# A change to a kernel

A Trainium2 kernel in raw Bass. Each change is traced through the code before it is run; then its result is given, and at the end why.

## The inputs

From the reference program:

~~~python
D_MODEL = 1024
BATCH = 1
SEQ = 512
DEPTH = 1
DEC_BATCH = 8
DEC_SEQ = 4
PAST_LEN = 256
PAGE_SIZE = 128
HEAD_DIM = 64
NSA_HEADS = D_MODEL // 128
NSA_KV_HEADS = 2
DSA_HEADS = D_MODEL // 128
DSA_KV_HEADS = 2
N_NSA_KV = 6
CMP_BLOCK = 32
CMP_STRIDE = 16
CMP_HIDDEN = 2 * HEAD_DIM
SEL_BLOCK = 64
N_SEL = 16
WINDOW = 512
IDX_HEADS = 4
IDX_DIM = 64
DSA_TOPK_MAX = 256
ROPE_THETA = 10000.0
Q_BLOCK = 128
EPS = 1e-6
NEG = -1e30
FORCED_SCORE = 1e4
IN_WIDTHS = (
    NSA_HEADS * HEAD_DIM,
    N_NSA_KV * NSA_KV_HEADS * HEAD_DIM,
    NSA_HEADS * 3,
    NSA_HEADS * HEAD_DIM,
    DSA_HEADS * HEAD_DIM,
    2 * DSA_KV_HEADS * HEAD_DIM,
    IDX_HEADS * IDX_DIM,
    IDX_DIM,
    IDX_HEADS,
    DSA_HEADS * HEAD_DIM,
    2 * D_MODEL,
)
IN_TOTAL = sum(IN_WIDTHS)
kernel_name = 'nsa_dsa_gated_hybrid_step'
_drawn_inputs = setup_inputs
def setup_inputs(seed: int = 0) -> dict:
    key = jax.random.key(seed)
    ks = jax.random.split(key, 20)
    f32 = jnp.float32
    n_pages = PAST_LEN // PAGE_SIZE
    n_used = DEC_BATCH * n_pages
    n_pool = n_used + (n_used + 3) // 4
    wb = min(WINDOW, PAST_LEN)
    width = NSA_HEADS * HEAD_DIM
    def nrm(k, shape, s=1.0):
        return jax.random.normal(k, shape, f32) * s
    page_table = jax.random.permutation(ks[0], n_pool)[:n_used].reshape(DEC_BATCH, n_pages).astype(jnp.int32)
    return {
        'x_prompt': nrm(ks[1], (BATCH, SEQ, D_MODEL)),
        'x_sample': nrm(ks[2], (DEC_BATCH, DEC_SEQ, D_MODEL)),
        'cache_nsa_kv': nrm(ks[3], (DEPTH, n_pool, PAGE_SIZE, 4, NSA_KV_HEADS, HEAD_DIM)),
        'cache_dsa_kv': nrm(ks[4], (DEPTH, n_pool, PAGE_SIZE, 2, DSA_KV_HEADS, HEAD_DIM)),
        'cache_dsa_idx_k': nrm(ks[5], (DEPTH, n_pool, PAGE_SIZE, IDX_DIM)),
        'state_nsa_win_kv': nrm(ks[6], (DEPTH, DEC_BATCH, wb, 2, NSA_KV_HEADS, HEAD_DIM)),
        'page_table': page_table,
        'c_prompt': nrm(ks[7], (BATCH, D_MODEL)),
        'c_sample': nrm(ks[8], (DEC_BATCH, D_MODEL)),
        'norm_g': 1.0 + nrm(ks[9], (DEPTH, D_MODEL), 0.02),
        'w_ada': nrm(ks[10], (DEPTH, D_MODEL, 3 * D_MODEL), 0.5 * D_MODEL ** -0.5),
        'b_ada': nrm(ks[11], (DEPTH, 3 * D_MODEL), 0.01),
        'w_in': nrm(ks[12], (DEPTH, D_MODEL, IN_TOTAL), D_MODEL ** -0.5),
        'cmp_pe': nrm(ks[13], (DEPTH, 2, CMP_BLOCK, HEAD_DIM), 0.1),
        'cmp_w1': nrm(ks[14], (DEPTH, 2, CMP_BLOCK * HEAD_DIM, CMP_HIDDEN), (CMP_BLOCK * HEAD_DIM) ** -0.5),
        'cmp_w2': nrm(ks[15], (DEPTH, 2, CMP_HIDDEN, HEAD_DIM), CMP_HIDDEN ** -0.5),
        'w_up_nsa': nrm(ks[16], (DEPTH, width, D_MODEL), width ** -0.5),
        'w_up_dsa': nrm(ks[17], (DEPTH, DSA_HEADS * HEAD_DIM, D_MODEL), (DSA_HEADS * HEAD_DIM) ** -0.5),
        'w_out': nrm(ks[18], (DEPTH, D_MODEL, D_MODEL), D_MODEL ** -0.5),
        'final_g': 1.0 + nrm(ks[19], (D_MODEL,), 0.02),
    }
def setup_inputs(seed=0):
    import zlib
    import numpy as np
    out = dict(_drawn_inputs(seed))
    spreads = {}
    factors = {'cache_nsa_kv': 4.409,
     'cache_dsa_kv': 2.688,
     'cache_dsa_idx_k': 3.016,
     'norm_g': 2.921,
     'b_ada': 4.218,
     'cmp_pe': 8.0,
     'cmp_w1': 3.86,
     'cmp_w2': 3.099,
     'final_g': 2.84}
    for name, (base, spread) in spreads.items():
        noise = np.random.default_rng([zlib.crc32(name.encode()), seed]).standard_normal(out[name].shape)
        drawn = base * np.exp(spread * noise) if base else spread * noise
        out[name] = jnp.asarray(drawn.astype(out[name].dtype))
    for name, factor in factors.items():
        out[name] = (out[name] * factor).astype(out[name].dtype)
    return out
~~~

## The kernel

This version passes the check below. Parts that the changes do not touch are left out, as marked.

~~~python
import math
from contextlib import ExitStack
import concourse.bass as bass
from concourse import mybir
F32 = mybir.dt.float32
F32R = mybir.dt.float32r
I32 = mybir.dt.int32
ALU = mybir.AluOpType
ACT = mybir.ActivationFunctionType
AX = mybir.AxisListType
P = 128
D = 1024
KT = D // P
# ... lines 14 to 20 left out
NT = 5
# ... lines 22 to 43 left out
CMP, SLC, WIN, DSA = range(4)
PLAIN, ROT, DSAQ = range(3)
# ... lines 46 to 48 left out
BY_SEVEN = [i for i, x in enumerate(JOBS) if x[0] in ("mn", "md")]
OPERANDS = [(0, 0, 0), (0, 1, 0), (0, 0, 2), (1, 0, 1), (0, 0, 4), (0, 1, 3), (1, 1, 0)]
PIECES = [7 if i in BY_SEVEN else 2 if k in ("un", "ud") else 4 for i, (k, _) in enumerate(JOBS)]
FIRST = [sum(PIECES[:i]) for i in range(len(JOBS) + 1)]
def loads_of(job):
    return 1 if JOBS[job][0] in ("un", "ud") else 2
def pieces_of_load(job, e):
# ... lines 56 to 96 stand in the diff
NSA_UNITS = [((SLC, 3),), ((WIN, 3),), CMP, ((SLC, 2), (WIN, 0)), ((WIN, 2), (SLC, 0)), ((SLC, 1), (WIN, 1))]
DSA_UNITS = [((DSA, 3),), ((DSA, 2), (DSA, 0)), ((DSA, 1),)]
def _plan_units():
    units = []
    for T in range(2):
        for j in (2 * T, 2 * T + 1):
            units.extend(("C", CMP, j) if x == CMP else ("P", x, j) for x in NSA_UNITS)
            if j % 2:
                units.insert(len(units) - 1, ("K", SLC, T))
        units += [("S", CMP, T), ("K", WIN, T), ("S", SLC, T), ("S", WIN, T)]
    units.insert(3, ("T", DSA))
    for j in range(4):
        units.extend(("P", x, j) for x in DSA_UNITS)
# ... lines 110 to 114 left out
def pieces_of(u):
    return [(*x, sum(P * (t + 1) for _, t in u[1][:k])) for k, x in enumerate(u[1])]
def columns(u):
    return sum(P * (t + 1) for _, t in u[1])
# ... lines 119 to 125 left out
ORD = [sum(REAL[:i]) for i in range(len(UNITS) + 1)]
AT = [sum(1 + (u[0] not in "CS") for u in UNITS[:i]) for i in range(len(UNITS) + 1)]
SIG = [sum(1 + (u[0] == "P") for u in UNITS[:i]) for i in range(len(UNITS) + 1)]
TURNS = [sum({"P": 2, "C": 2, "S": 1}.get(u[0], 0) for u in UNITS[:i]) for i in range(len(UNITS) + 1)]
LAST_OF = {owner(u): i for i, u in enumerate(UNITS) if REAL[i]}
FIRST_OF = {w: min(i for i, u in enumerate(UNITS) if REAL[i] and owner(u) == w) for w in LAST_OF}
# ... lines 132 to 135 left out
LOADS = []
def _plan_loads():
    def weights(job):
        LOADS.extend(("w", job, e) for e in range(loads_of(job)))
    for c, e in ((0, 0), (2, 0), (1, 1), (3, 1)):
# ... lines 141 to 150 stand in the diff
    for job in range(7, len(JOBS)):
        weights(job)
_plan_loads()
TILES = (4, 0, 1, 2, 3)
SAMPLED = [i for i, x in enumerate(JOBS) if x[0] in "Ty"]
SAMPLES_AT = {SAMPLED[-2]: (1, 3)}
SLOTS = 2
CHUNKS = (0, 2, 1, 3)
FIRST_SLOTS, N_FIRST = 4, 10
THIRD_SLOT = 8
MOD_BANK = {0: 5, 2: 6, 1: 4, 3: 5}
# ... lines 162 to 168 stand in the diff
    if LOADS[i][:2] == ("w", 0):
        return FIRST_SLOTS + LOADS[i][2]
    if i < N_FIRST:
        return ADA_SLOT[LOADS[i][1]][LOADS[i][2]]
    if LOADS[i][0] == "w" and LOADS[i][1] >= BY_SEVEN[0]:
        if JOBS[LOADS[i][1]][0] in ("un", "ud"):
            return 1
        return 0 if LOADS[i][2] else THIRD_SLOT
    return i % SLOTS
def before_in_slot(i):
    return max((k for k in range(i) if slot(k) == slot(i)), default=None)
LOAD_AT = {key: i for i, key in enumerate(LOADS)}
N_DMAS = {"w": 1, "ada": 1, "cmpw": 1, "kv": 8}
def dmas_of(key):
    if key[0] == "w" and JOBS[key[1]][0] in ("un", "ud", "z"):
        return 2
    if key[0] == "kv" and key[1] == WIN:
# ... lines 186 to 189 left out
    at = 0
# ... lines 191 to 245 left out
def build(nc, a, o):
    ctx = ExitStack()
    with ctx:
# ... lines 249 to 265 left out
        grow = sb("gate_rows", [P, 2, 3])
# ... lines 267 to 339 left out
        mod = stg[:, 2, 0:2048]
        rb_all = rope_b[:, :, :].rearrange("p a n -> p (a n)")
        c_raw = relu_d[:, :, :].rearrange("p a n -> p (a n)")
        ring = stage + [qT[q][:, :, :].rearrange("p j n -> p (j n)") for q in (PLAIN, ROT)]
        ring += [V_all[:, :, :, :].rearrange("p b t n -> p (b t n)"), score[:, :, :].rearrange("p t n -> p (t n)")]
        ring += [cached[:, :], qT[DSAQ][:, :, :].rearrange("p j n -> p (j n)"), tab[:, 512:2560]]
# ... lines 346 to 349 left out
        iqz = qT[DSAQ][0:HD, 0:2, :].rearrange("p j n -> p (j n)")
        iqa = qT[DSAQ][0:HD, 2, 0:P]
# ... lines 352 to 394 left out
        def arrived(eng, key):
            i = LOAD_AT[key]
            eng.wait_ge(loaded[slot(i)], 16 * sum(dmas_of(LOADS[k]) for k in range(i + 1) if slot(k) == slot(i)))
        def staged(key):
            if key[:2] == ("w", LAST):
                return w_last[:, key[2], :]
            return ring[slot(LOAD_AT[key])]
        def stg_quarters(buf):
            return stg[:, buf, 4 * 512:4 * 512 + P]
        def sample_parts(job, w):
# ... lines 405 to 408 left out
            if job in (J_NQ, J_DQ):
                pairs = w.rearrange("p (g j d) -> p j g d", g=2, j=4)
                return [(j, 0, pairs[:, j]) for j in range(4)]
# ... lines 412 to 415 left out
        def act_tiles(job, t):
            return 5 * sum(ACT_READS[:job]) + (place(t) + 1 if ACT_READS[job] else 0)
        def place(t):
            return TILES.index(t)
        def aux_wait(eng, kind, n):
            i = AUX_AT[(kind, n)]
# ... lines 422 to 428 stand in the diff
        POOL_SPLITS = FIRST[G0] + 2
        GA, GV = [0], [0]
        for kind, _ in G_JOBS:
            tiles = NT if kind == "y" else 4
            GA.append(GA[-1] + tiles * (G_EVAC[kind] == "a"))
            GV.append(GV[-1] + tiles * (G_EVAC[kind] == "v"))
# ... lines 435 to 439 left out
        def g_signals(g):
            return sum({"y": 3, "un": 2, "ud": 2}.get(k, 0) for k, _ in G_JOBS[:g])
        def tile_ready(eng, job, t):
            g = job - G0
# ... lines 444 to 461 left out
        def part(x, b):
# ... lines 463 to 472 left out
        def w_part(which, n, w):
            if n >= FIRST[LAST]:
                at = 1024 * (n - FIRST[LAST])
                return hT[which][:, :, :].rearrange("p k n -> p (k n)")[:, at:at + 1024]
            return whl[which][n % 2][:, :, :].rearrange("p k n -> p (k n)")[:, 0:2 * w]
# ... lines 478 to 481 left out
        def by_seven_before(n):
            return sum(piece(m)[0][1] in BY_SEVEN for m in range(n))
        def of_h(which, half, tokens):
            return hT[which][:, 4 * half:4 * half + 4, 272 * tokens:272 * tokens + 272]
        def of_whole(i):
            return whole[:, i, :].rearrange("p (k n) -> p k n", k=4)
        def sum_of_h(which, i):
            return sumsT[which][:, i] if i < 3 else of_h(which, 0, 1)
# ... lines 490 to 496 left out
        def split_views(n, which):
            key, half, w = piece(n)
            kind = JOBS[key[1]][0]
            dst, hi = w_part(which, n, w), w_part(0, n, w)
# ... lines 501 to 517 left out
        def before_evac(job):
            if job >= LAST - 1:
                return range(FIRST[job] + 2, FIRST[-1]) if job < LAST else ()
            if job == 0:
                return (FIRST[1],)
            return range(FIRST[job] + 2, FIRST[job + 1] + 1)
        def after_evac(job):
            return range(FIRST[job + 1] + 1, FIRST[job + 1] + 2) if job < LAST - 1 else ()
        def moves(kind, n, src, copy):
            if kind == "qi":
                return copy(qTi[:, n, 0:SEQ], src[:, :])
            if kind == "ki":
# ... lines 530 to 533 left out
            if kind == "kn":
                return copy(knew[n][:, :], src[:, 0:NS])
            if kind == "cmpT":
# ... lines 537 to 542 left out
            if kind == "ikT":
# ... lines 544 to 546 left out
            if kind == "qs":
# ... lines 548 to 551 left out
            if kind == "raw":
# ... lines 553 to 558 left out
            if kind == "ck":
# ... lines 560 to 562 left out
            if kind == "cvp":
                copy(cvD[0:NCP, 0:HD], src[0:NCP, 0:HD])
                return copy(cvD[32:32 + NCP, HD:P], src[32:32 + NCP, HD:P])
            assert kind == "cvs"
            return copy(cvS[0:NCS, 4 * n:4 * n + 4, :], src[0:NCS, :].rearrange("p (s c) -> p s c", s=4))
        DOTS = [x[2] for x in AUX if x[1] == "dots"]
# ... lines 569 to 572 left out
        def _(sp):
# ... lines 574 to 583 left out
            def cached_rows(step):
# ... lines 585 to 587 left out
                else:
                    sp.wait_ge(aux_done, AUX_AT[("ikT", 3) if step == 1 else ("raw", (0, 3))] + 1)
# ... lines 590 to 600 left out
            for i, key in enumerate(LOADS):
# ... lines 602 to 609 left out
                elif former is not None:
# ... lines 611 to 617 left out
                    elif old[0] == "cmpw":
                        sp.wait_ge(aux_done, AUX_AT[("hid", old[1])] + 1)
                    elif old[1] >= 4:
                        sp.wait_ge(aux_done, AUX_AT[("mod", old[1:])] + 1)
# ... lines 622 to 685 left out
        def _(pool):
# ... lines 687 to 712 left out
            for job in range(6):
# ... lines 714 to 721 left out
                for t in TILES:
# ... lines 723 to 729 left out
                    pool.tensor_tensor(dst, dst, rb, ALU.add).then_inc(roped, 1)
# ... lines 731 to 749 left out
            for u, unit in enumerate(UNITS):
# ... lines 751 to 755 left out
                if kind == "P":
                    m = len(b)
                    for g in range(2):
                        for k, (br, t, c0) in enumerate(pieces_of(unit)):
# ... lines 760 to 769 left out
                else:
                    n = NCS if b == CMP else NKS
                    pool.tensor_scalar(prob[:, u % 4, 0, 0:n], prob[:, u % 4, 0, 0:n], s[:, 8:9],
                                       1.0 if b == DSA else grow[:, j, b:b + 1], ALU.mult, ALU.mult)\
# ... lines 774 to 780 left out
        def _(pe):
            mm = pe.matmul
            def three(out, left, right, first, last, **kw):
                mm(out, left[0], right[0], start=first, stop=False, skip_group_check=True)
# ... lines 785 to 797 left out
            def modulation(c, e, out, alone):
                if e == 0 and alone:
                    bias(c, out)
                arrived(pe, ("ada", c, e))
                w = staged(("ada", c, e))[:, :].rearrange("p (k n) -> p k n", k=4)
# ... lines 803 to 818 left out
            def turn_mod(w, half):
# ... lines 820 to 822 left out
                for k in range(4 * half, 4 * half + 4):
                    last = mm(bank[7][:, 16 * (w * KT + k):16 * (w * KT + k) + 9],
                              mod[:, D * w + P * k:D * w + P * k + P], tb("gsel"), start=True, stop=True)
# ... lines 826 to 871 left out
            def samples(job, e):
                left = hS
                if JOBS[job] == ("y", 0):
                    left = mS
                    pe.wait_ge(mT_lo, 4 * e + 4)
                    if not e:
                        g_read(pe, job - G0 - 1, 2)
                        g_read(pe, job - G0 - 2, 2)
                elif JOBS[job] == ("y", 1):
                    left = mS
                    if not e:
                        g_read(pe, job - G0 - 1, place(4))
# ... lines 884 to 897 left out
            def token_major(job, left):
                for n in range(FIRST[job], FIRST[job + 1]):
# ... lines 900 to 908 left out
                    for t in range(4):
                        if q == 0 and job < G0:
                            pe.wait_ge(t_dve, NT * (job - 1) + place(t) + 1)
                        if q == 0 and JOBS[job] == ("y", 0):
                            g_read(pe, job - G0 - 1, t // 2)
                            g_read(pe, job - G0 - 2, t // 2)
                        for i in range(2):
                            k = 2 * q + i
                            last = three(bank[t][:, 0:w], [x[:, k, P * t:P * t + P] for x in left],
                                         [w_part(x, n, w)[:, i * w:i * w + w] for x in range(2)],
                                         q == 0 and i == 0, final and i == 1)
# ... lines 920 to 927 stand in the diff
                job, w = LAST, 512
                samples(job, 0)
                samples(job, 1)
                for t in range(4):
                    g_read(pe, job - G0 - 1, place(t))
# ... lines 933 to 954 left out
            def by_seven(job):
                g = job - G0
                n, at = FIRST[job], BY_SEVEN.index(job)
                u, v, w = banks_of(job)
                def product(q, out, moving, first, last):
                    left = [w_part(x, n + q, 512).rearrange("p (k n) -> p k n", k=4) for x in range(2)]
                    for k in range(4):
# ... lines 962 to 965 left out
                        for tile in range(2):
                            for x, m in ((0, 0), (1, 0), (0, 1)):
                                done = mm(out[:, tile, :], left[x][:, k, P * tile:P * tile + P], moving[m][:, k, :],
                                          start=(first and k + x + m == 0), stop=(last and k == 3 and m == 1),
# ... lines 970 to 993 left out
            def feature_major(job):
                kind, c = JOBS[job]
                g = job - G0
                each = blocks_of(job)
                tiles = KT // each
                for n in range(FIRST[job] + (job == G0), FIRST[job + 1]):
# ... lines 1000 to 1002 left out
                    left = [w_part(x, n, 512).rearrange("p (k n) -> p k n", k=tiles) for x in range(2)]
                    for x in range(each):
# ... lines 1005 to 1017 left out
                        for k in range(tiles):
                            mov = [y[:, k + (4 if kind == "ud" else 0), :] for y in (oz if each == 2 else hT)]
                            for w, m in ((0, 0), (1, 0), (0, 1)):
                                for h in range(2):
                                    last = mm(out[:, h, :], left[w][:, k, P * x:P * x + P], halves(mov[m])[:, h, :],
                                              start=(k == 0 and w + m == 0), stop=(k == tiles - 1 and m == 1),
# ... lines 1024 to 1026 left out
                    last.then_inc(piece_used, 1)
            def stg_tile(buf, t):
                return stg[0:rows(t), buf, 512 * t:512 * t + 512]
            def turn_tiles(out, pick, m=P):
# ... lines 1031 to 1039 stand in the diff
                        e = AUX[i - 3][3]
                        pe.wait_ge(aux_act if e == "a" else aux_dve, sum(x[3] == e for x in AUX[:i - 2]))
                    if kind == "mod":
                        last = modulation(*n, out, True)
                    elif kind == "modT":
                        aux_wait(pe, "mod", n)
# ... lines 1046 to 1048 left out
                    elif kind == "qi":
                        pe.wait_ge(roped, NT * (J_IDX + 1))
                        last = turn_tiles(out, lambda t: stg_tile(0, t)[:, P * n:P * n + P])
                    elif kind == "ki":
                        last = turn_tiles(out, lambda t: stg_tile(0, t)[:, 256:320], HD)
                    elif kind == "si":
                        pe.transpose(out[0:HD, 0:P], stg_quarters(0)[:, 0:HD], ident)
                        last = pe.transpose(out[0:HD, P:P + NS], stg_quarters(0)[0:NS, HD:P], ident[0:NS, 0:NS])
                    elif kind == "cmpT":
                        pe.wait_ge(t_act, act_tiles(J_KV, 3))
                        last = turn_tiles(out, lambda t: stg_tile(1, t)[:, P * n:P * n + P])
                    elif kind in ("k", "kn"):
                        job, c0 = {SLC: (J_KV, 256), DSA: (J_DKV, 0), WIN: (J_WIN, 0)}[n]
# ... lines 1062 to 1066 left out
                    elif kind == "ikT":
# ... lines 1068 to 1071 left out
                    elif kind == "sdots":
                        aux_wait(pe, "si", 0)
                        for m in range(4):
                            aux_wait(pe, "ikT", m)
# ... lines 1076 to 1079 left out
                    elif kind == "ssum":
                        pe.wait_ge(sdots_weighted, 1)
                        last = mm(out[0:NS, 0:NKS], tb("hsum"), relu_s[:, :], start=True, stop=True)
                    elif kind == "dots":
                        t, h = n
                        aux_wait(pe, "qi", h // 2)
                        aux_wait(pe, "ki", 0)
                        last = mm(out[:, 0:P * (t + 1)], qTi[:, h // 2, P * t:P * t + P],
                                  kzi[:, h % 2, 0:P * (t + 1)], start=True, stop=True)
                    elif kind in ("q", "qs"):
                        which, j = n if kind == "q" else (n, 0)
                        job, buf = {PLAIN: (J_NQ, 2), ROT: (J_NQ, 0), DSAQ: (J_DQ, 1)}[which]
                        if which == PLAIN:
# ... lines 1093 to 1101 left out
                    elif kind == "raw":
# ... lines 1103 to 1107 left out
                    elif kind == "hid":
                        arrived(pe, ("cmpw", n, 0))
                        for m in range(4):
                            aux_wait(pe, "raw", (n, m))
                        aux_wait(pe, "cmpT", 0)
                        aux_wait(pe, "cmpT", 1)
                        w1 = staged(("cmpw", n, 0))[:, :].rearrange("p (i n) -> p i n", i=16)
# ... lines 1115 to 1118 left out
                    elif kind == "ck":
                        aux_wait(pe, "hid", 0)
# ... lines 1121 to 1128 left out
                    elif kind == "cvp":
                        aux_wait(pe, "hid", 1)
# ... lines 1131 to 1134 left out
                    elif kind == "cvs":
# ... lines 1136 to 1139 left out
                    elif kind == "selx":
# ... lines 1141 to 1143 left out
                    elif kind == "grow":
# ... lines 1145 to 1157 left out
            for job in range(1, G0):
                token_major(job, hT)
            def banks_free(u):
                read = 0
                for h in range(AT[u], AT[u + 1]):
                    if h < 4:
                        pe.wait_ge(t_dve, NT * (G0 - 1) + place(h) + 1)
# ... lines 1165 to 1172 left out
            def scores(u):
# ... lines 1174 to 1186 left out
                elif kind == "P":
                    parts = pieces_of(unit)
                    for k, (br, t, c0) in enumerate(parts):
                        left = qT[ROT if br < DSA else DSAQ][:, unit[2], P * t:P * t + P]
# ... lines 1191 to 1196 left out
                elif kind == "C":
                    for t in range(4):
                        last = mm(out[0][:, 64 * t:64 * t + 64], qT[PLAIN][:, unit[2], P * t:P * t + P],
                                  ckD[:, :, :].rearrange("p g n -> p (g n)"), start=True, stop=True)
                    last.then_inc(s_done, 1)
                elif kind == "K":
                    key = ("kv", b, unit[2])
                    arrived(pe, key)
                    raw = staged(key)[:, :].rearrange("p (n c) -> p n c", n=8)
# ... lines 1206 to 1209 left out
                else:
                    T = unit[2]
# ... lines 1212 to 1248 left out
            def values(u):
# ... lines 1250 to 1255 left out
                first = u == FIRST_OF[w]
# ... lines 1257 to 1277 left out
                else:
                    T = unit[2]
                    mm(out[:, 0:P], pt[0:NS, 0, PAST:PAST + P], V[b][0:NS, 4, :], start=first, stop=False,
                       skip_group_check=True)
                    raw = staged(("kv", b, T))[:, :].rearrange("p (n c) -> p n c", n=8)
# ... lines 1283 to 1287 left out
            def turn_samples(u):
                for w, n in LAST_OF.items():
                    if n == u and OWNERS[w][0] in "ND":
                        T = OWNERS[w][1]
                        pe.wait_ge(oS_laid, SAMPLE_OWNERS.index(w) + 1)
                        pe.transpose(bank[6 + w % 2][:, P:2 * P], oS[:, T, :], ident).then_inc(oS_turned, 1)
            pe.wait_ge(aux_act, sum(x[3] == "a" for x in AUX))
            pe.wait_ge(aux_dve, sum(x[3] == "v" for x in AUX))
            def first_gate_tile(k):
                n = FIRST[G0]
# ... lines 1298 to 1322 left out
            for job in range(G0, len(JOBS)):
# ... lines 1324 to 1332 left out
        def _(act):
# ... lines 1334 to 1340 left out
            def own():
                if latest:
                    act.wait_ge(*latest)
            def link(ins):
                ins.then_inc(*tell(act_step))
                own()
# ... lines 1347 to 1361 left out
            def copy_mod(i):
# ... lines 1363 to 1367 left out
                A(mod[:, 512 * c:512 * c + 512], bank[MOD_BANK[c]][:, :], ACT.Copy).then_inc(*tell(mod_copied))
            def halves_hi(job, n):
# ... lines 1370 to 1377 left out
                own()
                act.wait_ge(piece_used, n - 1)
                A(half_of(dst, 1), half_of(src, 1), ACT.Copy).then_inc(*tell(hi_made))
            def split_hi(n):
                own()
# ... lines 1383 to 1394 left out
            def h_high(i):
                k = H_ORDER[i]
                act.wait_ge(h_made, i + 1)
                own()
# ... lines 1399 to 1413 left out
            def read_samples(job, st):
# ... lines 1415 to 1418 left out
                elif job == J_KV:
                    for q in (0, 1, 3):
                        A(st[:, P * q:P * q + P], quarter[q], ACT.Copy)
                    last = A(V[SLC][0:NS, 4, :], quarter[3], ACT.Copy)
                elif job == J_NQ:
                    last = A(stg_quarters(2), bank[4][:, 0:P], ACT.Copy)
                else:
                    A(st[:, P:2 * P], quarter[1], ACT.Copy)
                    last = A(V[DSA if job == J_DKV else WIN][0:NS, 4, :], quarter[1], ACT.Copy)
# ... lines 1428 to 1430 left out
            def read_tiles(job):
# ... lines 1432 to 1442 left out
                for t in TILES:
                    r = rows(t)
                    tile_ready(act, job, t)
                    own()
# ... lines 1447 to 1452 left out
                    elif job == J_KV:
                        A(st[:, 0:256], ps[:, 0:256], ACT.Copy)
                        A(st[:, 384:512], ps[:, 384:512], ACT.Copy)
                        last = A(V[SLC][0:r, t, :], ps[:, 384:512], ACT.Copy)
                    elif job == J_NQ:
                        last = A(by_pair(stg[0:r, 2, 512 * t:512 * t + 512]), by_group(ps[:, :]), ACT.Copy)
                    else:
                        A(st[:, 128:256], ps[:, 128:256], ACT.Copy)
                        last = A(V[DSA if job == J_DKV else WIN][0:r, t, :], ps[:, 128:256], ACT.Copy)
# ... lines 1462 to 1470 stand in the diff
                    if kind == "hid":
                        act.wait_ge(aux_done, i + 1)
                        if n:
                            act.wait_ge(aux_done, AUX_AT[("ck", 0)] + 1)
                        at = r_col(n, R_PE[n])
                        link(A(norm[:, 31:32], src[:, at:at + 1], ACT.Copy))
                        A(aT[:, :], src[:, 0:R_COLS], ACT.Silu, bias=norm[:, 31:32]).then_inc(*tell(aux_act))
                        continue
                    if kind == "dots":
                        d = DOTS.index(n)
                        if d >= 2:
                            act.wait_ge(score_added, d - 1)
                        act.wait_ge(aux_done, i + 1)
                        m = P * (n[0] + 1)
                        A(relu_d[:, d % 2, 0:m], src[:, 0:m], ACT.Relu, scale=IDX_SCALE).then_inc(*tell(aux_act))
                        continue
                    act.wait_ge(aux_done, i + 1)
                    if kind == "mod":
                        A(mod_part, src[:, :], ACT.Copy).then_inc(*tell(aux_act))
                        continue
                    if kind == "sdots":
                        A(relu_s[:, :], src[:, 0:NKS], ACT.Relu, scale=IDX_SCALE).then_inc(*tell(aux_act))
                        continue
                    if kind == "selx":
                        A(selS[:, n, :], src[:, 0:NKS], ACT.Copy).then_inc(*tell(aux_act))
# ... lines 1496 to 1503 stand in the diff
                    split_hi(n)
            act.wait_ge(aux_done, len(AUX))
            act.wait_ge(aux_dve, sum(x[3] == "v" for x in AUX))
            for i in range(len(UNITS) + LAG):
# ... lines 1508 to 1525 left out
                if i == LAG:
                    act.wait_ge(piece_used, FIRST[G0] + 1)
                    A(halves(z_raw[:, :]), psum[:, 6:8, 0:TOK // 2], ACT.Copy).then_inc(z_copied, 1)
                if i < len(UNITS):
# ... lines 1530 to 1534 left out
                    if kind == "K":
                        act.wait_ge(s_done, AT[i] + 2)
                        act.wait_ge(roped, NT * G0)
                        own()
# ... lines 1539 to 1543 left out
                    elif kind == "T":
                        act.wait_ge(s_done, AT[i] + 2)
                        own()
                        A(knew[DSA][:, :], src[1][:, 0:NS], ACT.Copy).then_inc(*tell(exped))
                    else:
                        if kind == "P":
                            m = len(b)
                            for g in range(2):
                                act.wait_ge(masked, SIG[i] + g + 1)
                                for k, (br, t, c0) in enumerate(pieces_of(UNITS[i])):
# ... lines 1554 to 1574 left out
            def merged_high(c, t):
                act.wait_ge(m_made, 4 * c + t + 1)
                own()
                A(mT[0][:, 4 * c + t, :], mt[:, t, :], ACT.Copy).then_inc(*tell(mT_hi))
            def by_seven(job):
                n, at = FIRST[job], BY_SEVEN.index(job)
                u, v, _ = banks_of(job)
                def snap(q, out, src):
                    act.wait_ge(piece_used, n + q + 1)
                    own()
                    A(out, src, ACT.Copy).then_inc(*tell(snapped))
                def squash(row, tokens, src, sums):
                    act.wait_ge(summed, 3 * at + sums)
                    own()
# ... lines 1589 to 1616 left out
            for job in range(G0, len(JOBS)):
                g = job - G0
# ... lines 1619 to 1630 left out
                for t in range(4 if kind != "y" else 0):
# ... lines 1632 to 1637 left out
                    if kind == "z":
                        n = 4 * c + t
                        tile_ready(act, job, t)
                        own()
# ... lines 1642 to 1653 left out
                if kind == "y":
                    for n in before_evac(job):
                        split_hi(n)
                    for i, t in enumerate(TILES):
                        r = rows(t)
                        act.wait_ge(y_sum, NT * c + i + 1)
                        own()
                        A(mt[0:r, 0, 0:512], yb[0:r, t, 512 * c:512 * c + 512], ACT.Square,
                          accum_out=norm[0:r, 2 * t + c:2 * t + c + 1]).then_inc(*tell(y_sq))
                        if c:
                            own()
# ... lines 1665 to 1674 left out
        def _(dve):
# ... lines 1676 to 1681 left out
            def own():
                if latest:
                    dve.wait_ge(*latest)
            def link(ins):
                ins.then_inc(*tell(dve_step))
                own()
# ... lines 1688 to 1697 left out
            ts(norm[:, 8:12], norm[:, 0:4], 1.0 / D, EPS, ALU.mult, ALU.add).then_inc(*tell(ms_made))
            ts(norm[0:NS, 12:13], norm[0:NS, 4:5], 1.0 / D, EPS, ALU.mult, ALU.add).then_inc(*tell(ms_made))
# ... lines 1700 to 1706 left out
            def make_ab(half):
# ... lines 1708 to 1710 left out
                stt(out=AB[:, 1, 4 * half:4 * half + 4], in0=mod_ps[:, 1], scalar=1.0,
                    in1=spread(gT[:, 4 * half:4 * half + 4], 2, 9), op0=ALU.add, op1=ALU.mult)\
                    .then_inc(*tell(ab_made))
                dve.wait_ge(ab_made, half + 1)
            def lo_of_h(i):
                own()
# ... lines 1717 to 1719 left out
            def make_h(i):
                k = H_ORDER[i]
                if k == KT:
                    dve.wait_ge(xs_turned, 1)
                    own()
# ... lines 1725 to 1727 left out
                    tt(tmp, tmp, spread(AB[:, 0, :, 1:9], 3, NEW), ALU.add).then_inc(*tell(h_made))
                else:
                    dve.wait_ge(x_turned, k + 1)
                    own()
                    ts(h_flat(i, k), bank[X_BANK[k]][:, :], AB[:, 1, k, 0:1], AB[:, 0, k, 0:1], ALU.mult, ALU.add)\
# ... lines 1733 to 1754 left out
            def split_lo(n):
                own()
                if piece(n)[0][1] in BY_SEVEN:
# ... lines 1758 to 1762 left out
                    own()
# ... lines 1764 to 1772 left out
            def read_tiles(job):
# ... lines 1774 to 1785 left out
                for t in TILES:
# ... lines 1787 to 1791 left out
                    own()
# ... lines 1793 to 1808 left out
                        cos, sin = (spread(spread(y, 1, 4), 1, 2) for y in (cos, sin))
                    else:
                        x, ra, rb = (y.rearrange("p (h d) -> p h d", h=H) for y in (x, ra, rb))
                        cos, sin = (spread(y, 1, H) for y in (cos, sin))
# ... lines 1813 to 1821 stand in the diff
                    if kind == "dots":
                        d = DOTS.index(n)
                        t, h = n
                        m = P * (t + 1)
                        aux_wait(dve, "dots", n)
# ... lines 1827 to 1830 left out
                        stt(out=score[:, t - 1, 0:m], in0=relu_d[:, d % 2, 0:m], scalar=iw[:, t, h:h + 1], in1=acc,
                            op0=ALU.mult, op1=ALU.add).then_inc(*tell(score_added))
                        continue
                    if kind == "sdots":
                        aux_wait(dve, "sdots", 0)
# ... lines 1836 to 1840 left out
                    if kind == "modT":
                        dve.wait_ge(aux_done, i + 1)
                        own()
                        c, e = n
                        dst = gateT[:, 4 * (c - 4):4 * (c - 4) + 4, :]
                        part_t = src[:, 0:64].rearrange("p (k n) -> p k n", k=4)[:, :, 0:9]
                        if e == 0:
                            cp(dst, part_t).then_inc(*tell(aux_dve))
# ... lines 1849 to 1859 stand in the diff
                    elif kind == "grow":
                        link(tt(gtmp[:, :], src[:, 0:24], tb("headmask"), ALU.mult))
                        dve.tensor_reduce(grow[:, n, :], gtmp[:, :].rearrange("p (h b) -> p b h", b=3), AX.X, ALU.add)\
                            .then_inc(*tell(aux_dve))
                    elif kind == "si":
# ... lines 1865 to 1869 left out
                    else:
                        moves(kind, n, src, lambda o, x: cp(o, x)).then_inc(*tell(aux_dve))
            def take_top(row, n):
# ... lines 1873 to 1878 stand in the diff
                own()
                return ts(row, row, 0.99 * TAKEN, NEG, ALU.is_gt, ALU.mult)
            SELECT_AT = tuple(range(7, 29, 2))
            def select_step(n):
                own()
# ... lines 1884 to 1892 left out
            def select_samples():
                dve.wait_ge(aux_dve, sum(x[3] == "v" for x in AUX[:AUX_AT[("ssum", 0)] + 1]))
                dve.wait_ge(score_added, len(DOTS))
                for n in range(TOPK_S // 8):
                    take_top(scoreS[:, :], NS)
                link(dve.max(top8[0:NS, :], scoreS[:, :]))
                link(dve.memset(top8[0:NS, TOPK_S % 8:8], TAKEN))
# ... lines 1900 to 1914 stand in the diff
            link(ts(gv, gv, tb("vis"), None, ALU.mult))
            dve.wait_ge(aux_act, sum(x[3] == "a" for x in AUX))
            def mask_max(u):
# ... lines 1918 to 1924 left out
                if kind == "K":
                    m = KV_ORDER.index((b, UNITS[u][2]))
                    dve.wait_ge(s_done, AT[u] + 1)
                    dve.wait_ge(roped, NT * G0)
# ... lines 1929 to 1933 left out
                def masked_min(x, mask, at):
                    return dve.tensor_tensor_reduce(out=x, in0=x, in1=mask, scale=-SCALE, scalar=-TAKEN, op0=ALU.add,
                                                    op1=ALU.min, accum_out=s[:, at:at + 1])
                if kind == "P":
                    for g in range(2):
                        dve.wait_ge(s_done, AT[u] + g + 1)
                        for k, (br, t, c0) in enumerate(pieces_of(UNITS[u])):
# ... lines 1941 to 1945 left out
                elif kind == "C":
# ... lines 1947 to 1949 left out
                    link(tt(x.rearrange(rows4, g=2, n=32), src[0][:, 0:2 * P].rearrange(rows4, g=2, n=32),
                            spread(tb("mcmp").rearrange("p (t n) -> p t n", n=32), 2, 2), ALU.add))
                    link(dve.tensor_reduce(cmp_stats[:, 0, :], by_row(x), AX.X, ALU.max))
                    tt(by_row(x), by_row(x), spread(cmp_stats[:, 0, :], 2, 32), ALU.subtract).then_inc(*tell(masked))
                else:
                    T = UNITS[u][2]
# ... lines 1956 to 1959 left out
            def gate_over_sum(u):
# ... lines 1961 to 1967 left out
                if kind == "C":
                    j = UNITS[u][2]
                    link(dve.tensor_reduce(cmp_stats[:, 1, :], by_row(prob[:, u % 4, 0, 0:2 * P]), AX.X, ALU.add))
# ... lines 1971 to 2027 left out
            def unsplit(i, half, tokens):
                own()
                tt(of_whole(i), of_h(0, half, tokens).bitcast(F32), of_h(1, half, tokens).bitcast(F32), ALU.add)\
                    .then_inc(*tell(dve_step))
            def sum_whole(out, x, y):
                own()
                tt(of_whole(out), of_whole(x), of_whole(y), ALU.subtract).then_inc(*tell(sumT_made))
            def low_of_sum(i):
                own()
# ... lines 2037 to 2039 left out
            def weight_sum(job, out, x, y, op):
                own()
                tt(weights(job, *out), weights(job, *x), weights(job, *y), op).then_inc(*tell(sum_made))
            def first_sum(job):
                arrived(dve, ("w", job, 1))
                weight_sum(job, (1, 0), (1, 0), (1, 1), ALU.add)
            def second_sum(job):
                weight_sum(job, (0, 0), (1, 0), (0, 0), ALU.subtract)
            def oz_low(n):
                own()
                dve.wait_ge(oz_hi, n + 1)
                tt(oz[1][:, n, :], oT[:, n, :], oz[0][:, n, :].bitcast(F32), ALU.subtract).then_inc(*tell(oz_lo))
            def merge(c, t):
                own()
                tt(mt[:, t, :], mt[:, t, :], sg2[:, t, :], ALU.add).then_inc(*tell(m_made))
                own()
# ... lines 2056 to 2059 left out
            def by_seven(job):
                n, at = FIRST[job], BY_SEVEN.index(job)
                u, v, w = banks_of(job)
                def add(q, row, tokens, src, copy, i):
                    dve.wait_ge(piece_used, n + q + 1)
                    dve.wait_ge(snapped, 3 * at + i)
                    own()
                    tt(out_of(job, row, tokens), src, copy, ALU.add).then_inc(*tell(summed))
# ... lines 2068 to 2071 left out
                add(1, 0, 0, w, partial[:, 0], 1)
# ... lines 2073 to 2089 left out
            for job in range(G0, len(JOBS)):
# ... lines 2091 to 2100 left out
                for t in range(4 if kind != "y" else 0):
# ... lines 2102 to 2138 left out
                    elif kind in ("un", "ud"):
# ... lines 2140 to 2146 left out
                        tt(part(dst, t), product(job, t), part(gate, t), ALU.mult).then_inc(*tell(g_dve))
                        if kind == "ud" and c:
                            merge(c, t)
                if kind == "y":
# ... lines 2151 to 2161 left out
                    for i, t in enumerate(TILES):
# ... lines 2163 to 2179 left out
                        tt(y, y, tmp, ALU.add).then_inc(*tell(y_sum))
# ... lines 2181 to 2213 left out
~~~

## The check

Each version is built for the chip and then run in the instruction-level simulator with its race detector on. The run must end, and the outputs must be finite and agree with the reference within bounds. A version can fail by a data race, a semaphore race, a deadlock, NaN or inf, wrong values, a read of memory that it has not written, or a refusal by the build. The simulator fills memory that was never written with NaN and refuses most reads of bytes that still belong to an earlier tile. The race detector takes semaphore waits and drains, with what follows from them, as order. Queue order serves between TensorE's matmuls and transposes, except in the row-tile case below; on another engine it does not order a compute instruction's write after an earlier compute instruction's read, whatever the distance. It also counts as data races, when nothing orders them, two engines on one PSUM bank and 32-partition quadrant, reads included; two matmuls from different row tiles of one tiling mode into one bank and quadrant; and two Pool instructions in which different Q7 cores both read or both write the same 16 partitions, the cores being counted from each operand's start partition. A wait on an engine's compute instruction covers its earlier compute instructions. Most reads of SBUF or PSUM bytes last written under another tensor's name are refused, padding included.

## Change 1, to the kernel above

~~~diff
--- before.py
+++ after.py
@@ -56,41 +56,31 @@
     return 6 + e if job in BY_SEVEN else 2 * e + 2
 def _plan_aux():
     aux = []
-    def add(at, kind, n, e):
-        aux.append((at, kind, n, e))
-    def queries(at, which, pairs):
-        for j in pairs:
-            add(at, "q", (which, j), "av"[j % 2])
-    for kind, n, e in (("mod", (4, 0), "a"), ("qi", 0, "a"), ("modT", (4, 0), "v"), ("qi", 1, "v"), ("ki", 0, "a"),
-                       ("si", 0, "v")):
-        add(1, kind, n, e)
-    for kind, n, e in (("cmpT", 0, "v"), ("cmpT", 1, "a"), ("k", SLC, "a"), ("kn", SLC, "v"), ("ikT", 0, "a"),
-                       ("ikT", 1, "v"), ("ikT", 2, "a"), ("ikT", 3, "v")):
-        add(2, kind, n, e)
-    for t in (1, 2, 3):
-        for h in range(4):
-            add(2, "dots", (t, h), "a")
-            if (t, h) == (1, 1):
-                add(2, "sdots", 0, "a")
-    add(2, "ssum", 0, "v")
-    queries(3, PLAIN, range(4))
-    add(3, "qs", PLAIN, "v")
-    queries(3, ROT, range(2))
-    for n in range(4):
-        add(3, "raw", (0, n), "av"[n % 2])
-    queries(3, ROT, range(2, 4))
-    for kind, n, e in (("qs", ROT, "v"), ("hid", 0, "a"), ("mod", (4, 1), "a"), ("ck", 0, "v"), ("modT", (4, 1), "v")):
-        add(3, kind, n, e)
-    queries(4, DSAQ, range(2))
-    for n in range(4):
-        add(4, "raw", (1, n), "av"[n % 2])
-    queries(4, DSAQ, range(2, 4))
-    for kind, n, e in (("qs", DSAQ, "v"), ("hid", 1, "a"), ("mod", (5, 0), "a"), ("cvp", 0, "v"), ("cvs", 0, "a"),
-                       ("cvs", 1, "v"), ("modT", (5, 0), "v")):
-        add(4, kind, n, e)
-    for kind, n, e in (("mod", (5, 1), "a"), ("selx", 0, "a"), ("selx", 1, "a"), ("modT", (5, 1), "v"),
-                       ("grow", 0, "v"), ("grow", 1, "v"), ("k", WIN, "a"), ("kn", WIN, "v")):
-        add(5, kind, n, e)
+    def add(job, part, *works):
+        aux.extend(((job, part), kind, n, e) for kind, n, e in works)
+    def queries(which, pairs):
+        return [("q", (which, j), "av"[j % 2]) for j in pairs]
+    def raws(which):
+        return [("raw", (which, n), "av"[n % 2]) for n in range(4)]
+    def dots(*tiles):
+        return [("dots", (t, h), "a") for t in tiles for h in range(4)]
+    add(1, 0, ("mod", (4, 0), "a"))
+    add(1, 1, ("qi", 0, "a"), ("qi", 1, "v"), ("ki", 0, "a"), ("si", 0, "v"))
+    add(1, 2, ("modT", (4, 0), "v"), *dots(1))
+    add(2, 0, ("ikT", 0, "a"), ("ikT", 1, "v"), ("ikT", 2, "a"), ("ikT", 3, "v"), ("sdots", 0, "a"))
+    add(2, 1, ("ssum", 0, "v"), ("cmpT", 0, "v"), ("cmpT", 1, "a"), ("k", SLC, "a"), ("kn", SLC, "v"), *dots(2))
+    add(2, 2, *dots(3))
+    add(3, 0, ("mod", (4, 1), "a"), *queries(PLAIN, range(4)), ("qs", PLAIN, "v"))
+    raw, q = raws(0), queries(ROT, range(4))
+    add(3, 1, ("modT", (4, 1), "v"), q[0], raw[1], raw[0], q[1], raw[2], raw[3])
+    add(3, 2, q[2], q[3], ("qs", ROT, "v"), ("hid", 0, "a"))
+    raw, q = raws(1), queries(DSAQ, range(4))
+    add(4, 0, ("mod", (5, 0), "a"), ("ck", 0, "v"), q[0], q[1])
+    add(4, 1, ("modT", (5, 0), "v"), q[2], raw[1], raw[0], q[3], raw[2], raw[3])
+    add(4, 2, ("qs", DSAQ, "v"), ("hid", 1, "a"))
+    add(5, 0, ("selx", 0, "a"), ("selx", 1, "a"), ("cvp", 0, "v"), ("cvs", 0, "a"), ("cvs", 1, "v"))
+    add(5, 1, ("mod", (5, 1), "a"), ("grow", 0, "v"), ("grow", 1, "v"))
+    add(5, 2, ("modT", (5, 1), "v"), ("k", WIN, "a"), ("kn", WIN, "v"))
     return aux
 AUX = _plan_aux()
 AUX_AT = {(k, n): i for i, (_, k, n, _) in enumerate(AUX)}
@@ -141,10 +131,10 @@
         LOADS.extend(("ada", c, h) for h in range(2))
         if c >= 2:
             LOADS.append(("w", 0, e))
-    for job, extra in ((1, [("ada", 4, 0)]), (2, []),
-                       (3, [("cmpw", 0, 0), ("ada", 4, 1)]),
-                       (4, [("cmpw", 1, 0), ("ada", 5, 0)]), (5, [("ada", 5, 1)])):
-        LOADS.extend([("w", job, 0), *extra, ("w", job, 1)])
+    for job, first, second in ((1, [("ada", 4, 0)], []), (2, [], []),
+                               (3, [("ada", 4, 1)], [("cmpw", 0, 0)]),
+                               (4, [("ada", 5, 0)], [("cmpw", 1, 0)]), (5, [("ada", 5, 1)], [])):
+        LOADS.extend([("w", job, 0), *first, ("w", job, 1), *second])
     LOADS.append(("w", 6, 0))
     LOADS.extend(("kv", b, T) for b, T in KV_ORDER)
     LOADS.append(("w", 6, 1))
@@ -162,7 +152,7 @@
 X_BANK = (0, 1, 2, 3, 6, 4, 5, 7)
 ADA_SLOT = {0: (0, 1), 2: (2, 3), 1: (6, 7), 3: (0, 1)}
 H_ORDER = [0, 1, 2, 3, 4, 5, KT, 6, 7]
-CACHED_BEFORE = [("w", 1, 1), ("w", 3, 0), ("cmpw", 1, 0)]
+CACHED_BEFORE = [("w", 1, 1), ("w", 3, 0), ("w", 4, 0)]
 def slot(i):
     if LOADS[i][:2] == ("w", len(JOBS) - 1):
         return 2 + LOADS[i][2]
@@ -422,7 +412,7 @@
             e = AUX[i][3]
             eng.wait_ge(aux_act if e == "a" else aux_dve, sum(x[3] == e for x in AUX[:i + 1]))
         def aux_last_read(job):
-            return sum(x[0] <= job + 1 for x in AUX)
+            return sum(x[0][0] <= job + 1 for x in AUX)
         def job_pieces(job):
             return range(FIRST[job], FIRST[job + 1])
         G0 = 6
@@ -920,8 +910,8 @@
                         if final and t < 3:
                             last.then_inc(t_done if job < G0 else g_done, 1)
                     last.then_inc(piece_used, 1)
-                    if q == 0 and job < G0:
-                        aux(job)
+                    if q < 3 and job < G0:
+                        aux(job, q)
                     if JOBS[job] == ("y", 0) and q in (1, 2):
                         residual_gate(q - 1)
             def last_job(left):
@@ -1031,9 +1021,9 @@
                 for t in range(4):
                     last = pe.transpose(out[0:m, P * t:P * t + P], pick(t), ident)
                 return last
-            def aux(slot):
+            def aux(job, part):
                 for i, (at, kind, n, _) in enumerate(AUX):
-                    if at != slot:
+                    if at != (job, part):
                         continue
                     out = bank[5 + i % 3]
                     if i >= 3:
@@ -1462,9 +1452,9 @@
                         if job == J_WIN:
                             last = A(gates[0:r, t, :], ps[:, 256:280], ACT.Sigmoid)
                     last.then_inc(*tell(t_act))
-            def aux(slot):
+            def aux(job, part):
                 for i, (at, kind, n, e) in enumerate(AUX):
-                    if at != slot or e != "a":
+                    if at != (job, part) or e != "a":
                         continue
                     src = bank[5 + i % 3]
                     own()
@@ -1496,8 +1486,8 @@
                         continue
                     moves(kind, n, src, lambda o, x: A(o, x, ACT.Copy)).then_inc(*tell(aux_act))
             for job in range(G0):
-                aux(job)
-                for n in before_evac(job):
+                for third, n in enumerate(before_evac(job)):
+                    aux(job, third)
                     split_hi(n)
                 read_tiles(job)
                 for n in after_evac(job):
@@ -1813,9 +1803,9 @@
                     tt(ra, x, cos, ALU.mult)
                     tt(rb[..., 0:32], x[..., 32:64], sin[..., 0:32], ALU.mult)
                     tt(rb[..., 32:64], x[..., 0:32], sin[..., 32:64], ALU.mult).then_inc(*tell(t_dve))
-            def aux(slot):
+            def aux(job, part):
                 for i, (at, kind, n, e) in enumerate(AUX):
-                    if at != slot:
+                    if at != (job, part):
                         continue
                     src = bank[5 + i % 3]
                     own()
@@ -1849,11 +1839,6 @@
                         else:
                             tt(dst, dst, part_t, ALU.add).then_inc(*tell(aux_dve))
                         continue
-                    if kind == "ck":
-                        rounds(2, 8)
-                    elif kind == "cvp":
-                        rounds(2, 4)
-                        rounds(3, 4)
                     dve.wait_ge(aux_done, i + 1)
                     if kind == "ssum":
                         tt(scoreS[:, :], src[0:NS, 0:NKS], tb("midx", NS), ALU.add).then_inc(*tell(aux_dve))
@@ -1873,6 +1858,7 @@
                 link(dve.max(top8[0:n, :], row))
                 link(dve.match_replace(out=row, in_to_replace=top8[0:n, :], in_values=row, imm_value=TAKEN))
             def rounds(t, count):
+                own()
                 for _ in range(count):
                     take_top(score[:, t - 1, 0:P * (t + 1)], P)
             def mask_rest(row):
@@ -1900,15 +1886,15 @@
                 link(dve.match_replace(out=scoreS[:, :], in_to_replace=top8[0:NS, :], in_values=scoreS[:, :],
                                        imm_value=TAKEN))
                 mask_rest(scoreS[:, :]).then_inc(*tell(sel_made))
+            ROUNDS = {(1, 2): (1, 4), (2, 0): (1, 4), (2, 1): (1, 4), (2, 2): (1, 4), (3, 0): (2, 4), (3, 1): (2, 4),
+                      (3, 2): (2, 8), (4, 0): (3, 2), (4, 1): (3, 3), (5, 0): (3, 2), (5, 1): (3, 2), (5, 2): (3, 3)}
             for job in range(G0):
-                aux(job)
-                if job == 2:
-                    rounds(1, 16)
-                elif job == 3:
-                    select_samples()
-                    rounds(2, 4)
-                elif job > 3:
-                    rounds(3, 4)
+                for third in range(3):
+                    aux(job, third)
+                    if (job, third) == (4, 2):
+                        select_samples()
+                    elif (job, third) in ROUNDS:
+                        rounds(*ROUNDS[job, third])
                 read_tiles(job)
             dve.wait_ge(t_act, act_tiles(J_WIN, 3))
             gv = gates[:, 0, :].rearrange("p (h b) -> p h b", b=3)[:, :, 0]
~~~

### Trace

1. Hunks in order.
- `_plan_aux`: entries are keyed `(job, part)` and reordered. This moves banks `5 + i % 3`, the counts on `aux_done`, `aux_act` and `aux_dve`, and the dot products into jobs 1 and 2.
- `_plan_loads`: `("ada", 4, 1)` now precedes `("w", 3, 1)` and `cmpw 0` follows it. Job 4 changes alike, so `stage` slots 0 and 1 change hands.
- `CACHED_BEFORE`: step 2 goes before `("w", 4, 0)`.
- `aux_last_read`: reads `x[0][0]`.
- PE `token_major`: `aux(job, q)` for q = 0, 1, 2.
- PE, ACT and DVE `aux`: signature and test.
- ACT job loop: `aux(job, third)` before each `split_hi`.
- DVE `aux`: the `ck` and `cvp` rounds are removed. `rounds` gets `own()`. `ROUNDS` spreads the work, and `select_samples` moves to (4, 2).

2. Does every engine visit every entry once, in list order? `add` calls ascend from (1,0) to (5,2). PE visits q 0, 1, 2 of each four-piece job, and DVE uses `range(3)`. ACT enumerates `before_evac(job)`: for jobs 1 to 5, `range(FIRST[job] + 2, FIRST[job + 1] + 1)` has three members with four pieces. Job 0 gives one member and has no entries. All three engines agree, so counts taken over prefixes of `AUX` stay true.

3. Do the three rotating banks stay guarded? First entries: i=0 `mod` bank 5, i=1 `qi 0` bank 6, i=2 `qi 1` bank 7, i=3 `ki` bank 5. PE at i=3 takes `e = AUX[0][3]` = "a" and waits `aux_act` >= 1. At i=5, `modT(4,0)`, it waits for entry 2, an "a v" count of one on `aux_dve`. A middle one is `sdots`, read from PSUM by ACT alone into `relu_s`. The last entry, `kn WIN`, follows the same formula. The bank guard is computed from the list, so reordering leaves it exact.

4. Can ACT and PE lock through the splits? For job 1, PE runs piece 0, aux part 0, piece 1, part 1, piece 2. Piece 1's high half comes from `after_evac(0)`. Piece 2's comes after ACT's aux(1,0), which needs only PE part 0. Piece 3's follows aux(1,1), already issued by PE before piece 2. The next job's piece 0 follows aux(1,2), issued after piece 2. Each ACT need lies earlier in PE's stream, and `split_hi(n)` waiting `piece_used` n-1 asks for piece n-2. No cycle here.

5. Load slots. The first ten are fixed. Then: 10 w1,0 slot 0; 11 ada4,0 slot 1; 12 w1,1 slot 0; 13 w2,0 slot 1; 14 w2,1 slot 0; 15 w3,0 slot 1; 16 ada4,1 slot 0; 17 w3,1 slot 1; 18 cmpw0 slot 0; 19 w4,0 slot 1; 20 ada5,0 slot 0; 21 w4,1 slot 1; 22 cmpw1 slot 0; 23 w5,0 slot 1; 24 ada5,1 slot 0; 25 w5,1 slot 1; 26 w6,0 slot 0. The count is unchanged, so later parity is too.

6. Does SP's order deadlock with these?
- Load 18 waits for `mod(4,1)`, in (3,0), which needs load 16. `hid 0` in (3,2) needs 18.
- Load 19 waits for the splits of w3,1 and, for cached step 2, for `("raw", (0, 3))`, in (3,1). That needs cached step 1, sent before load 15, whose wait is `ikT 3`, in (2,0).
- Load 20 waits for `hid 0`; `mod(5,0)` in (4,0) follows it.
- Load 22 waits for `mod(5,0)`; `hid 1` in (4,2) follows.
- Load 24 waits for `hid 1`, and `mod(5,1)` sits in (5,1).
- Load 26 waits for `mod(5,1)`, and its first split comes after aux(5,2).

Every wait points to work reachable without the waiting load.

7. Is `cached` overwritten too early or read too late? Step 2 waits on `raw(0,3)`, still the last raw of its set although 1 now precedes 0, and all four precede it on PE. `raw(1,*)` in (4,1) comes after step 2. The swap raises one question: PE's arrival wait for the cached rows is in lines 1103-1107, left out. A wait made only for index 0 would leave index 1 uncovered; the printed lines do not show this, and it stays open.

8. Dot products. `("dots", (1, 0..3))` now run in (1,2). `qi`, `ki` are earlier entries in (1,1), and PE waits for both. `score` is ring slot 5, which held `("w", 0, 1)`. Its first write by DVE follows ACT's relu, which follows PE's dot after job 1's piece 2, so job 0's weights have been split and used. `iw` comes from job 0's evacuation; its exact writer is hidden, but `roped` for all of job 0 precedes `qi`. ACT's `score_added >= d - 1` for d=2 needs DVE's d=0, processed in the same part with no rounds in front. For d=4 in (2,1), DVE needs only its own earlier aux work. For d=11 it needs ten additions, likewise available.

9. `sdots` in (2,0) follows `ikT 0..3`, and PE waits for each plus `si`. `ssum` in (2,1) waits `sdots_weighted`, which DVE raises during aux(2,0). Its operands in `qT[DSAQ]` (`iqz`, `iqa`) are not overwritten until the DSAQ queries in (4,0). That order closes.

10. Are the rounds complete? Tile 1: 4+4+4+4 = 16, before 16. Tile 2: 4+4+8 = 16, before 8+2... The old lines give `rounds(2, 8)`, `rounds(2, 4)`, `rounds(2, 4)`: 8+4+4 = 16. Tile 3: 2+3+2+2+3 = 12, before 4+4+4 = 12. Tile 1 starts at (1,2) after its four dots; tile 2 starts at (3,0), dots in (2,1); tile 3 starts at (4,0), dots in (2,2). The first `dve.max` reads what the last `stt` wrote, and the new `own()` waits on the latest signal. The Trainium skill's VectorE page says program order alone does not make a read-after-write safe there, so that call matters; links inside `take_top` cover the rest.

11. `select_samples` at (4,2) waits for `ssum` and all twelve `score_added`. `top8` is shared, but the preceding rounds end in a `link`. `selx` at (5,0) comes after `sel_made` in DVE order, and DVE's intervening `read_tiles(4)` needs nothing of PE past job 4. No cycle.

12. `aT` and staging. `hid 1` in ACT waits for `ck 0`, in (4,0), before rewriting `aT`; `cvp` and `cvs` read it in (5,0), after (4,2). `raw(1,*)` copies wait for their own `aux_done`, beyond `hid 0`. `aux_last_read(job)` counts jobs up to job+1; `cmpT` and `k SLC` are still in job 2, the NQ reads in 3 and the DQ reads in 4, so each staging read stays inside that bound. `modT(4,0)` still precedes `mod(4,1)`'s overwrite of `mod_part`; where `mod_part` lives is hidden.

13. Weighing: no printed line gives a cycle, a lost round or an unguarded bank. The riskiest new access is DVE's early write of `score` in job 1, over slot 5, closed by the chain PE piece waits, `aux_done`, `aux_wait(dve, "dots", n)`. What remains is the hidden wait of `raw` with index 1 first, which would be a data race if keyed on index 0. The forecast is a pass.

Verdict before the run: it passes the check (chance of passing: 80 in 100).

### Result

The version deadlocked.

~~~text
DeadlockException: Deadlock detected!
simulate(): machine quiescent with 7 timeline(s) still parked — deadlock:
  Core 0: ACT waits for PE, PE waits for ACT.
  Core 0: ACT is stuck at I-6057 (Activation, kernel.py:1475): aux_done (Sem154) is 19 and must be >= 21. PE I-2413 (Matmult, kernel.py:1077) would add 1, but comes 1 instruction after I-2412, where PE is stuck; 24 more instructions would add to it.
  Core 0: PE is stuck at I-2412 (EventSemaphore, just before kernel.py:1077): aux_act (Sem155) is 12 and must be >= 14. ACT I-6057 (Activation, kernel.py:1475) would add 1, but ACT is stuck at it; 26 more instructions would add to it.
  Core 0: PL is stuck at I-1468 (EventSemaphore, just before kernel.py:695): hi_made (Sem122) is 11 and must be >= 12. ACT I-6073 (Activation, kernel.py:1383) would add 1, but comes 8 instructions after I-6057, where ACT is stuck; 64 more instructions would add to it.
  Core 0: DVE is stuck at I-7395 (TensorCopy, kernel.py:1856): aux_done (Sem154) is 19 and must be >= 20. PE I-2413 (Matmult, kernel.py:1077) would add 1, but comes 1 instruction after I-2412, where PE is stuck; 24 more instructions would add to it.
  Core 0: SP is stuck at I-538 (EventSemaphore, just before kernel.py:649): lo_made (Sem123) is 11 and must be >= 12. PL I-1469 (TensorTensor, kernel.py:695) would add 1, but comes 1 instruction after I-1468, where PL is stuck; 64 more instructions would add to it.
~~~

## Trying a fix

The message puts PE before the dots matmul, waiting for aux_act 14. Only the bank guard of entry 24, `("dots", (3, 0))`, asks for that, yet aux_done is 19. Entries 19 to 23 were never issued: ACT wants 21 for entry 20, DVE 20 for entry 19. The change renamed the parameter of PE's `aux` to `job, part`, but the `k`/`kn` branch assigns `job, c0` and the `q`/`qs` branch assigns `job, buf`. After `("k", SLC)`, entry 18, `at != (job, part)` compares with the staging job, so `kn` and four dots are dropped. The same loss after each later `k`, `q` or `qs` drops 20 more: 44 signals for 69 entries, the message's 19 + 1 + 24. The PL and SP waits follow from ACT's. A repair must keep the loop's key apart from `job`; one parameter tuple covers both branches. ACT's and DVE's printed loops assign no `job`.

~~~diff
--- before.py
+++ after.py
@@ -1022,7 +1022,7 @@
                     last = pe.transpose(out[0:m, P * t:P * t + P], pick(t), ident)
                 return last
-            def aux(job, part):
+            def aux(*slot):
                 for i, (at, kind, n, _) in enumerate(AUX):
-                    if at != (job, part):
+                    if at != slot:
                         continue
                     out = bank[5 + i % 3]
~~~

The call `aux(job, q)` now gives a tuple that neither branch assigns, so PE issues all 69 entries in list order and the counts of the three engines agree. ACT's 12 + 1 + 26 already equals its 39 entries. The name `slot` was the old parameter, so left-out lines cannot depend on the outer function. The risk is what the deadlock hid: a left-out arrival wait of `raw` keyed on index 0, or a new order over staging. A pass is still the likelier outcome. Chance of passing: 76 in 100.

The patched version passed the check.

The run confirms the cause: with one parameter tuple TensorE issues every entry, and the reordered list passes (not run on a chip). The patch cures the fault and gives up no part of the change, since the order of the list and the call sites stay. The forecast's risks, one resting on left-out lines of `raw`, did not show. ACT's and DVE's `aux(job, part)` keep the fragile signature, though their printed loops assign neither name.

## Why change 1 failed

The rule is Python scoping, seen in the code: an assignment to a parameter inside the loop changes what each later trip tests. `J_KV` cannot be 2, because `cmpT` in job 2's aux already waits for `act_tiles(J_KV, 3)`. Before the change the test was `at != slot`, and no printed line of the loop rebinds `slot`. A chip would hang too: the matmuls are absent from the program, and the hang page of the Trainium skill names unsatisfiable waits as a cause.

The trace in hindsight. Step 2 went wrong: "All three engines agree". It compared the calls and the order of `AUX`, but assumed that `(job, part)` keeps its value throughout the loop. Running (2, 1) by hand past its fourth entry would have shown the skip. Step 1 noted only "signature and test".

Step 3's claim that "reordering leaves it exact" and step 4's "Each ACT need lies earlier in PE's stream" rest on step 2 and fall with it. So does step 6's claim that every wait points to reachable work, and step 8's count of additions past the first tile. Step 7's "all four precede it on PE" falls as well: in (3, 1) the loop rebinds `job` at `q[0]` and skips all four `raw` entries. Step 11's "No cycle" falls too, since its twelve `score_added` need the skipped dots, and so does step 13's "no printed line gives a cycle".

Step 10's sums of rounds hold, though its "before 8+2..." is a slip. The question that step 7 left open, `raw` with index 1 first, brought no failure in the patched version.

To carry over. When a change renames or splits a parameter that a helper tests inside its loop, search the whole loop body for assignments to those names, and run one call past the first entry that makes such an assignment.
